# A change to a kernel

A Trainium2 kernel in raw Bass. Each change is traced through the code before it is run; then its result is given, and at the end why.

## The inputs

From the reference program:

~~~python
D_MODEL = 1024
BATCH = 1
SEQ = 512
DEPTH = 1
EPS = 1e-6
NEG_INF = -1e30
FORCE_SCORE = 1e4
N_BRANCH = 3
GMLP_WIDTH = 1024
GMLP_GROUPS = 4
GMLP_GROUP_DIM = GMLP_WIDTH // GMLP_GROUPS
GMLP_CHUNK = 128
NSA_HEADS = 16
NSA_KV_GROUPS = 4
NSA_HEAD_DIM = 64
NSA_HPG = NSA_HEADS // NSA_KV_GROUPS
NSA_Q_WIDTH = NSA_HEADS * NSA_HEAD_DIM
NSA_KV_WIDTH = NSA_KV_GROUPS * NSA_HEAD_DIM
CMP_BLOCK = 32
CMP_STRIDE = 16
CMP_HIDDEN = 256
SEL_BLOCK = 64
SEL_TOP_N = 16
WINDOW = 512
NSA_Q_CHUNK = 64
RNN_WIDTH = 1024
RNN_HEADS = 16
RNN_HEAD_DIM = RNN_WIDTH // RNN_HEADS
CONV_WIDTH = 4
LRU_C = 8.0
D_FF = -(-8 * D_MODEL // (3 * 256)) * 256
IN_SPLITS = (GMLP_WIDTH, GMLP_WIDTH, NSA_Q_WIDTH, 6 * NSA_KV_WIDTH, N_BRANCH * NSA_HEADS, RNN_WIDTH, RNN_WIDTH, N_BRANCH * D_MODEL)
D_IN = sum(IN_SPLITS)
DEPTH_2 = 2
HEAD_DIM = 64
N_HEADS_A = 8
N_HEADS_B = 8
N_KV_HEADS_B = 2
DILATED_BRANCHES = ((128, 1), (512, 4), (2048, 16))
WINDOW_B = 128
REL_BUCKETS = 32
RWKV_HEAD = 64
def setup_inputs(seed=0):
    out = dict(first_inputs(seed))
    for name, value in second_inputs(seed + 1).items():
        if name != "x":
            out[name + "_2"] = value
    return out
def setup_inputs(seed=0):
    import zlib
    import numpy as np
    out = dict(_drawn_inputs(seed))
    spreads = {}
    factors = {'gmlp_ln_b': 2.707,
     'nsa_pe_k': 8.0,
     'rnn_ba': 4.947,
     'rnn_bx': 3.595,
     'attn_sink_2': 8.0,
     'rk_gn_w_2': 2.744,
     'rk_gn_b_2': 6.57,
     'rk_w1_2': 6.127,
     'rk_w2_2': 5.954}
    for name, (base, spread) in spreads.items():
        noise = np.random.default_rng([zlib.crc32(name.encode()), seed]).standard_normal(out[name].shape)
        drawn = base * np.exp(spread * noise) if base else spread * noise
        out[name] = __import__('jax').numpy.asarray(drawn.astype(out[name].dtype))
    for name, factor in factors.items():
        out[name] = (out[name] * factor).astype(out[name].dtype)
    return out
~~~

## The kernel

This version passes the check below. Parts that the changes do not touch are left out, as marked.

~~~python
import math
import numpy as np
import concourse.bass as bass
from concourse import mybir
F32 = mybir.dt.float32
F32R = mybir.dt.float32r
BF16 = mybir.dt.bfloat16
ALU = mybir.AluOpType
ACT = mybir.ActivationFunctionType
AX = mybir.AxisListType
P = 128
S = 512
D = 1024
NB = D // P
QT = S // P
# ... lines 16 to 41 left out
GROUPS = (("w_v", "w_u", "w_q", "w_kv"), ("w_vt",), ("w_rg", "w_xr", "w_mb0", "w_mb1", "w_mb2", "w_o"),
          ("w_fi0", "w_fo0", "w_fi1", "w_fo1"), ("w_a2", "w_va"), ("w_ao",), ("w_m100", "w_m200", "w_m101", "w_m201"),
# ... lines 44 to 48 left out
STREAM += [("w_a2", 14 * 1024), ("w_va", 4096), ("w_ao", 8192)]
# ... lines 50 to 91 left out
    def at(self, *event):
        if self.counting:
            return self.values.get(event)
        return self.values[event]
# ... lines 96 to 98 left out
    def wait_ge(self, mark):
        if mark is None or self.signals.counting:
            return
        sem, value = mark
        if self.met.get(sem.name, 0) < value:
            self.met[sem.name] = value
            self.e.wait_ge(sem, value)
# ... lines 106 to 122 left out
def memory(nc, I, out):
    g = Core()
    g.I, g.out, g.sig = I, out, Signals(nc)
    g.at = g.sig.at
# ... lines 127 to 131 left out
    g.bank_of, g.bank_last, g.turn, g.rotating = {}, {}, 0, ROT
    def area(name, at, n, dtype=F32):
# ... lines 134 to 167 left out
    g.vec, at = {}, 0
# ... lines 169 to 180 left out
    L.hs = pair("h", W0, NB * S)
# ... lines 182 to 192 left out
    L.pre.nx, L.pre.out, L.pre.next_gain, L.pre.parts, L.pre.turned = "pre_mix", by_tokens(L.yB), L.yC[:, 0:2, :].rearrange(
        "p a b -> p (a b)"), L.hs, None
# ... lines 195 to 215 left out
    a = Shelf("compressed", W0 + 3 * NB * S + 4 * S, 4 * S)
    L.hid = a.take3(4, P)
    L.kc = a.take3(4, 2 * NCMP)
    L.w2 = a.take(4 * 64).rearrange("p (a b c) -> p a b c", a=2, b=2)
    a = Shelf("nsa_heads", SLOT0, 6 * UNIT)
    L.PT = [a.take(S) for _ in range(4)]
    late = [a.take(S) for _ in range(2)]
    L.PT += [a.take(S) for _ in range(2)] + [L.yC[:, j, :] for j in range(4, 8)] + late
    a.take(UNIT)
    L.PC = [a.take(S) for _ in range(2)]
    assert SPLIT0["w_rg"] % 3 == 0
    L.Pc = L.yC[:, 0:4, :].rearrange("p a b -> p (a b)")[:, 0:QT * 16 * NCMP].rearrange(
        "p (q h n) -> p q h n", q=QT, n=NCMP)
    a = Shelf("rglru", W1, END - W1)
    L.xc, L.ii = a.take3(NB, S), a.take3(NB, S)
    a.take(NB * S)
    L.rr, L.gl = three(x_area, S), L.yC
    gate_at = W1 + a.top
    L.bda, L.bdx = a.take3(NB, 64), a.take3(NB, 64)
    L.a2 = a.take(S)
    L.xs = [a.take(S + 3) for _ in range(2)]
    L.c8, L.hb = a.take(NB), a.take(2 * NB)
    L.sp_t = a.take3(6, NB)
    high = [area(f"y_hi{j}", at, NB * S, F32R) for j, at in enumerate((W1 + 2 * NB * S, W1))]
    low = [area(f"y_lo{j}", at, NB * S, F32R) for j, at in enumerate([W0 + c * NB * S for c in (2, 3, 4)] + [W1 + NB * S])]
    L.ys = [[high[c % 2], low[c]] for c in range(4)]
    L.mg = L.ii
    a = Shelf("merge", gate_at, 3 * S)
    L.gt, L.tt = [a.take(S) for _ in range(2)], a.take(S)
    F = Core()
    g.F = F
    F.hs = pair("ffn_h", W0, NB * S)
    F.prs = pair("ffn_p", W0 + 2 * NB * S, HFF * S)
    a = Shelf("ffn", W0 + 2 * NB * S + 2 * HFF * S, END - W0 - 2 * NB * S - 2 * HFF * S)
    F.sg, F.px = ([a.take(S) for _ in range(2)] for _ in range(2))
    ffn_out, ffn_gains = a.take3(QT, D), a.take(2 * D)
    A = Core()
    g.A = A
    A.hs = pair("attn_h", W0, NB * S)
    W2 = W0 + 2 * NB * S
    a = Shelf("attn", W2, 2 * NB * S + 6 * S + QT * S + QT * P + 16)
    A.qT, A.kT, A.kb = a.take3(NB, S), a.take3(4, S), a.take3(2, S)
    A.VA, A.VB = a.take3(QT, S), a.take3(QT, P)
    outs = W2 + a.top
    a.take(NB * S)
    A.sink, A.below = a.take(8), a.take(8)
    W2B = W2 + a.size
    a = Shelf("attn_late", W0, 2 * NB * S)
    late = [a.take3(QT, S) for _ in range(4)]
    a = Shelf("attn_heads", W2B, 2 * QT * S + (ATT_SLOTS - 12) * S + 3 * 2 * 8 * QT)
    A.Pb = [a.take3(QT, S) for _ in range(2)] + late
    A.PT = [a.take(S) for _ in range(ATT_SLOTS - 12)]
    A.nm = a.take(3 * 2 * 8 * QT).rearrange("p (n h c q) -> p n h c q", n=3, h=2, q=QT)
    a = Shelf("attn_in", W2B + 2 * QT * S, 3 * 1024 + 16 + S)
    A.oh, A.tab, A.bv, A.mask, A.vbT = a.take(1024), a.take(16), a.take(1024), a.take(1024), a.take(S)
    a = Shelf("attn_bias", W2B + 2 * QT * S + a.size, 6 * 896)
    A.BT = [a.take(896) for _ in range(6)]
    A.late_PT = [a.ap[:, j * S:(j + 1) * S] for j in range(8)]
    a = Shelf("attn_slots", SLOT0, 12 * S)
    A.PT += [a.take(S) for _ in range(12)]
    A.os = [area("attn_o_hi", outs, NB * S, F32R), area("attn_o_lo", W2, NB * S, F32R)]
    a = Shelf("attn_out", W2B, QT * D + 2 * D)
    attn_out, attn_gains = a.take3(QT, D), a.take(2 * D)
    g.M = []
    for layer in range(2):
        M = Core()
        g.M.append(M)
        at = W0 + layer * 2 * NB * S
        M.hs = pair(f"mlp{layer}_h", at, NB * S)
        M.hids = pair(f"mlp{layer}_p", at + 2 * NB * S, HMLP * S)
        a = Shelf(f"mlp{layer}", W0 if layer else W0 + 2 * NB * S + 2 * HMLP * S, 2 * NB * S)
        M.relu, M.square = ([a.take(S) for _ in range(2)] for _ in range(2))
        M.out, M.gains = a.take3(QT, D), a.take(2 * D)
    R = Core()
    g.R = R
    a = Shelf("rwkv", W0, 3 * NB * S + 4 * S)
    R.kv = a.take(2 * NB * S).rearrange("p (a b s) -> p a b s", a=2, s=S)
    R.rT = a.take3(NB, S)
    R.kT, R.vT = R.kv[:, 0], R.kv[:, 1]
    R.hT = R.vT
    R.lw, R.la = a.take(S), a.take(S)
    R.tg = a.take3(2, S)
    W3 = W0 + a.size
    R.mixes = [pair(f"mix{j}", W3 + 2 * j * NB * S, NB * S) for j in range(2)]
    a = Shelf("rwkv_in", W3 + 4 * NB * S, 48 + 3 * S)
    a.take(48)
    R.raw = [a.take(S) for _ in range(3)]
    R.small = pair("mix_small", W3 + 4 * NB * S + a.size, 3 * S)
    R.kept = three(x_area, S)
    a = Shelf("rwkv_own", W3 + 4 * NB * S + 48 + 3 * S + 2 * 3 * S, 48 + QT * P)
    R.own, R.scaled = a.take(48), a.take3(QT, P)
    R.diag = area("rwkv_diag", W0, 3 * len(ON_PE) * P).rearrange("p (k a f) -> p k a f", a=3, f=P)
    R.AR = [g.slots[(PIECE0["w_ro"] + (j + 1) % 3) % RING].rearrange("p (d c a t) -> p d c a t", d=2, a=2, t=CH) for j in range(3)]
    R.BR = [x_area[:, 2048 * j:2048 * (j + 1)].rearrange("p (a u t) -> p a u t", a=2, t=CH) for j in range(2)]
    a = Shelf("scan_a", SLOT0, 3 * UNIT)
    R.LK = a.take(2048).rearrange("p (a u t) -> p a u t", a=2, t=CH)
    R.X = a.take3(2 * NCH, CH)
# ... lines 313 to 355 left out
    L.t = outcome("merge", ("w_o",), NB, "pre_ffn", "w_fi0", by_tokens(L.yA), L.yB[:, 0:4, :].rearrange("p a b -> p (a b)"), F.hs,
                  stage="merge")
    F.t = outcome("ffn", ("w_fo0", "w_fo1"), HFF, "attn", "w_a2", ffn_out, ffn_gains, A.hs, F.sg, stage="ffn")
    A.t = outcome("attn_out", ("w_ao",), NB, "mlp0", "w_m100", attn_out, attn_gains, g.M[0].hs, stage="attn_out")
    M = g.M[0]
    M.t = outcome("mlp0_out", ("w_m200", "w_m201"), HMLP, "rwkv", "w_rr", M.out, M.gains, None, M.relu, R.hT)
    R.t = outcome("rwkv_out", ("w_ro",), NB, "mlp1", "w_m110", rwkv_out, rwkv_gains, g.M[1].hs, stage="rwkv_out")
# ... lines 363 to 365 left out
def cols(parts, k):
    return [p[:, k * S:(k + 1) * S] for p in parts]
def bank(g, pe, key, i=None):
    if i is None:
        i = g.turn % g.rotating
        g.turn += 1
# ... lines 372 to 376 left out
def filled(g, lane, key):
    lane.wait_ge(g.at("filled", key))
    return g.psum[g.bank_of[key]]
# ... lines 380 to 401 left out
def act_unit(g, act, s):
# ... lines 403 to 407 left out
    elif before_in_ring(s) >= 0:
# ... lines 409 to 418 left out
def gemm_steps(name, kt, blocks):
    last = GROUP_END[GROUP_OF[name]]
    for nb in blocks:
        late = []
        for n in range(nb * kt, (nb + 1) * kt):
            if n % 8 == 7 and SPLIT0[name] + n // 8 + 3 < last:
                if n < (nb + 1) * kt - 1:
                    yield "unit", SPLIT0[name] + n // 8 + 3
                else:
                    late = [("unit", SPLIT0[name] + n // 8 + 3)]
        yield "block", nb
        yield from late
def token_steps(name, sets):
    last = GROUP_END[GROUP_OF[name]]
    for n in range(sets):
        for k in range(1, NB, 2):
            s = SPLIT0[name] + (n * NB + k) // 2 + 3
            if k == NB - 1:
                for qt in range(QT):
                    yield "block", (n, qt)
            if s < last:
                yield "unit", s
def pe_gemm(g, pe, name, kt, blocks, part, ready, reads=False, after=None):
    for nb in blocks:
        key = (name, nb)
        ps = bank(g, pe, key)
        for k in range(kt):
            n = nb * kt + k
            s = SPLIT0[name] + n // 8
            hi, lo = (q[:, (n % 8) * P:(n % 8 + 1) * P] for q in halves(g, s))
            xh, xl = part(nb, k)
            pe.wait_ge(g.at("high", s))
            pe.wait_ge(g.at("low", s))
            for event in ready(nb, k):
                pe.wait_ge(g.at(*event))
            pe.e.matmul(ps[:, :], hi, xh, start=k == 0, stop=False, skip_group_check=True)
            pe.e.matmul(ps[:, :], hi, xl, start=False, stop=False, skip_group_check=True)
            m = pe.e.matmul(ps[:, :], lo, xh, start=False, stop=k == kt - 1, skip_group_check=True)
            if k == kt - 1:
                m.then_inc(*pe.up("pe_block", ("filled", key)))
            elif n % 8 == 7 or (reads and nb == blocks[-1]):
                m.then_inc(*pe.up("pe_part"))
            if n % 8 == 7:
                pe.mark("unit_read", s)
            if reads and nb == blocks[-1]:
# ... lines 464 to 470 stand in the diff
        else:
            banks = [g.psum[g.bank_of[(name, (0, qt))]] for qt in range(QT)]
        for k in range(0 if n else begun, NB):
            s = SPLIT0[name] + (n * NB + k) // 2
            hi, lo = (q[:, (k % 2) * 512:(k % 2) * 512 + 512] for q in halves(g, s))
            pe.wait_ge(g.at("high", s))
            pe.wait_ge(g.at("low", s))
            for qt, ps in enumerate(banks):
                for event in ready(k, qt):
                    pe.wait_ge(g.at(*event))
                xh, xl = (p[:, qt * P:(qt + 1) * P] for p in part(k))
                pe.e.matmul(ps[:, :], xh, hi, start=k == 0, stop=False, skip_group_check=True)
                pe.e.matmul(ps[:, :], xh, lo, start=False, stop=False, skip_group_check=True)
                m = pe.e.matmul(ps[:, :], xl, hi, start=False, stop=k == NB - 1, skip_group_check=True)
                if k == NB - 1:
                    m.then_inc(*pe.up("pe_block", ("filled", (name, (n, qt)))))
                elif k % 2 == 1 and qt == QT - 1:
# ... lines 488 to 493 stand in the diff
ON_PE = (4, 5, 6, 7)
def by_pe(c, k):
    return c == 0 and k in ON_PE
def out_steps(name, kt, last):
    for f in range(2 * kt):
        s = SPLIT0[name] + f // 2 + 3
        if f % 2 and s < GROUP_END[GROUP_OF[name]]:
            yield "unit", s
        if f == kt - 1 or (f == 2 * kt - 1 and not last):
            for q in range(QT):
                yield "block", (f // kt, q)
def seam_steps(name, kt):
    last = SPLIT0[name] + kt - 1
    apart = {kt - 6: last, kt - 4: last + 1, kt - 2: last + 2} if kt == NB else {kt - 3: last, kt + 1: last + 1, kt + 2: last + 2}
    for f in range(2 * kt - 8):
        s = SPLIT0[name] + f // 2 + 3
        if f % 2 and s < last:
            yield "unit", s
        if f in apart:
            yield "unit", apart[f]
        if f == kt - 1:
            for q in range(QT):
                yield "block", (0, q)
def half_of(n):
    return slice(n * 512, n * 512 + 512)
def pe_out_product(g, pe, ps, name, kt, n, k, q, part, ready, last):
    f = n * kt + k
    s = SPLIT0[name] + f // 2
    hi, lo = (w[:, half_of(f % 2)] for w in halves(g, s))
    xh, xl = (x[:, q * P:(q + 1) * P] for x in part(k))
    pe.wait_ge(g.at("high", s))
    pe.wait_ge(g.at("low", s))
    for event in ready(k):
        pe.wait_ge(g.at(*event))
    pe.e.matmul(ps[:, :], xh, hi, start=k == 0, stop=False, skip_group_check=True)
    pe.e.matmul(ps[:, :], xh, lo, start=False, stop=False, skip_group_check=True)
    m = pe.e.matmul(ps[:, :], xl, hi, start=False, stop=k == last, skip_group_check=True)
    if k == last:
        m.then_inc(*pe.up("pe_block", ("filled", (name, (n, q)))))
    elif f % 2 and q == QT - 1:
        m.then_inc(*pe.up("pe_part"))
    if f % 2 and q == QT - 1:
        pe.mark("unit_read", s)
def pe_seam_gemm(g, pe, name, kt, part, ready, t):
    banks = [bank(g, pe, (name, (0, q))) for q in range(QT)]
    for k in range(kt):
        for q in range(QT):
            pe_out_product(g, pe, banks[q], name, kt, 0, k, q, part, ready, kt - 1)
    banks = [bank(g, pe, (name, (1, q))) for q in range(QT)]
    for k in range(kt - 8):
        for q in range(QT):
            pe_out_product(g, pe, banks[q], name, kt, 1, k, q, part, ready, kt - 3)
    for q in range(QT):
        for k in (kt - 8, kt - 7, kt - 6, kt - 5, kt - 2, kt - 1, kt - 4, kt - 3):
            pe_out_product(g, pe, banks[q], name, kt, 1, k, q, part, ready, kt - 3)
# ... lines 549 to 551 left out
def pe_half_block(g, pe, t, nb, half):
    key, s, at = (t.next, nb), SPLIT0[t.next] + nb, 2 * P * half
# ... lines 554 to 556 left out
    for k in range(NB):
        hi, lo = (w[:, k * P:(k + 1) * P] for w in halves(g, s))
        xh, xl = (x[:, at:at + 2 * P] for x in cols(t.parts, k))
# ... lines 560 to 578 left out
def pe_out_gemm(g, pe, name, kt, part, ready, t=None):
    for n in range(2):
        banks = [bank(g, pe, (name, (n, q))) for q in range(QT)]
        late = LATE if t and n else 0
        for k, q in [(k, q) for k in range(kt - late) for q in range(QT)] + [(k, q) for q in range(QT) for k in range(kt - late, kt)]:
            if late and t.nx and q == QT - 1 and k in (kt - late + 2, kt - 1):
# ... lines 585 to 588 left out
            xh, xl = (x[:, q * P:(q + 1) * P] for x in part(k))
            pe.wait_ge(g.at("high", s))
            pe.wait_ge(g.at("low", s))
            for event in ready(k):
# ... lines 593 to 599 left out
            elif f % 2 and q == QT - 1:
# ... lines 601 to 642 left out
def turned_part(t, part, q, c):
    return part.rearrange("p (k t) -> p k t", t=S)[:, 4 * c:4 * c + 4, q * P:(q + 1) * P]
def act_turned(g, act, t, q, columns=(0, 1)):
    if t.turned is not None:
        for c in range(2):
            drain_copy(g, act, ("turned", t.nx, q, c), t.turned[:, 4 * c:4 * c + 4, q * P:(q + 1) * P], turned_block(g, act, t, q, c),
# ... lines 649 to 656 left out
def turned_events(nx, k):
    return [(part, (nx, q, k // 4)) for q in range(QT) for part in ("part_high", "part_low")]
# ... lines 659 to 676 left out
def act_out(g, act, t):
# ... lines 678 to 683 left out
    for q in range(QT):
        act_out_square(g, act, t, 1, q)
        act_out_root(g, act, t, q)
        if not t.nx:
            continue
# ... lines 689 to 733 left out
def dve_seam(g, dve, t, steps):
    for what, i in steps:
        if what == "unit":
            low_unit(g, dve, i)
        elif t.junk:
# ... lines 739 to 754 left out
def dve_out(g, dve, t):
    for what, i in out_steps(t.last, t.kt, True):
        if what == "unit":
            low_unit(g, dve, i)
        elif t.junk:
# ... lines 760 to 787 left out
def first_part_copies(g, lane, t):
    for what, i in out_steps(t.weights[0], t.kt, False):
        if what == "unit":
            act_unit(g, lane, i) if lane.name == "act" else low_unit(g, lane, i)
        elif turns(i[1]) == lane.name:
            key = (t.weights[0], i)
            drain_copy(g, lane, key, t.out[:, i[1], half_of(i[0])], filled(g, lane, key)[:, :], ("first_part", t.name, *i))
def high_part(g, act, key, src, part):
    act.e.activation(part[0], src, ACT.Copy).then_inc(*act.up("act_part_high", ("part_high", key)))
def low_part(g, lane, key, src, part):
    lane.wait_ge(g.at("part_high", key))
    lane.e.tensor_tensor(part[1], src, part[0].bitcast(F32), ALU.subtract).then_inc(
# ... lines 800 to 802 left out
def drain_copy(g, lane, key, dst, src, *events, last=True):
    events = events + ((("drained", key),) if last else ())
    if lane.name == "act":
        return lane.e.activation(dst, src, ACT.Copy).then_inc(*lane.up("act_drained", *events))
    return lane.e.tensor_copy(dst, src).then_inc(*lane.up("dve_drained", *events))
def turns(nb):
    return "act" if nb % 2 else "dve"
def part_of(parts):
    return lambda nb, k: cols(parts, k)
def pe_first_products(g, pe, q):
# ... lines 813 to 816 left out
    for part in ("part_high", "part_low"):
        pe.wait_ge(g.at(part, ("pre_mix", q, 0)))
    for k in range(2):
        hi, lo = (w[:, half_of(k)] for w in halves(g, s))
        xh, xl = (x[:, q * P:(q + 1) * P] for x in cols(L.hs, k))
# ... lines 822 to 825 left out
def pe_front(g, pe):
# ... lines 827 to 829 left out
    g.turn += 2 * QT
# ... lines 831 to 833 left out
    pe_token_gemm(g, pe, "w_v", 2, lambda k: cols(L.hs, k), lambda k, q: [(part, ("pre_mix", q, k // 4)) for part in ("part_high", "part_low")],
                  begun=2)
    pe.wait_ge(g.at("consts"))
    pe.wait_ge(g.at("bdm"))
    pe_gemm(g, pe, "w_u", NB, range(NB), part_of(L.hs), lambda nb, k: ())
# ... lines 839 to 847 left out
def act_front(g, act):
# ... lines 849 to 865 left out
    for what, i in token_steps("w_v", 2):
        if what == "unit":
            act_unit(g, act, i)
            continue
        half, qt = i
# ... lines 871 to 873 left out
    for what, i in gemm_steps("w_u", NB, range(NB)):
        if what == "unit":
            act_unit(g, act, i)
            continue
# ... lines 878 to 888 left out
def dve_front(g, dve):
# ... lines 890 to 909 left out
        for qt in range(QT):
# ... lines 911 to 917 left out
    for qt in range(QT):
        dve.e.tensor_scalar(L.V[:, qt, :], L.V[:, qt, :], st[:, qt, 0:1], None, ALU.subtract).then_inc(
            *dve.up("dve_ln", ("centred", qt)))
    for what, i in gemm_steps("w_u", NB, range(NB)):
        if what == "unit":
            low_unit(g, dve, i)
            continue
# ... lines 925 to 944 left out
    L, I = g.L1, g.I
# ... lines 946 to 959 left out
def pe_nsa_in(g, pe):
    L = g.L1
    pe_gemm(g, pe, "w_q", NB, range(NB), part_of(L.hs), lambda nb, k: ())
    pe_gemm(g, pe, "w_kv", NB, range(7), part_of(L.hs), lambda nb, k: ())
# ... lines 964 to 966 left out
    for k in range(NB):
        xh, xl = cols(L.hs, k)
# ... lines 969 to 973 left out
    pe_gemm(g, pe, "w_kv", NB, range(7, 8), part_of(L.hs), lambda nb, k: ())
    ps = bank(g, pe, "gates_t")
    pe.wait_ge(g.at("drained", "gates"))
    for qt in range(QT):
# ... lines 978 to 993 left out
def act_nsa_in(g, act):
    L = g.L1
    fence(g, act, "front")
    for what, i in gemm_steps("w_q", NB, range(NB)):
        if what == "unit":
            act_unit(g, act, i)
        elif turns(i) == "act":
# ... lines 1001 to 1006 left out
    for what, i in gemm_steps("w_kv", NB, range(8)):
        if what == "unit":
            act_unit(g, act, i)
        elif turns(i) == "act":
            for n, (dst, src) in enumerate(kv_parts(L, i, filled(g, act, ("w_kv", i)))):
                drain_copy(g, act, ("w_kv", i), dst, src, last=n == 3)
# ... lines 1013 to 1016 left out
def dve_nsa_in(g, dve):
    L = g.L1
    fence(g, dve, "front")
    for what, i in gemm_steps("w_q", NB, range(NB)):
        if what == "unit":
            low_unit(g, dve, i)
        elif turns(i) == "dve":
# ... lines 1024 to 1026 left out
    for what, i in gemm_steps("w_kv", NB, range(8)):
        if what == "unit":
            low_unit(g, dve, i)
        elif turns(i) == "dve":
            for n, (dst, src) in enumerate(kv_parts(L, i, filled(g, dve, ("w_kv", i)))):
                drain_copy(g, dve, ("w_kv", i), dst, src, last=n == 3)
            if i == 6:
                drain_copy(g, dve, "gates", L.gT[0:48, :], filled(g, dve, "gates")[0:48, :])
    end(g, dve, "nsa_in")
def pool_nsa_in(g, pool):
    L, I = g.L1, g.I
# ... lines 1038 to 1056 left out
def pe_compress(g, pe):
# ... lines 1058 to 1091 left out
    for qt in range(QT):
# ... lines 1093 to 1097 left out
    pe_token_gemm(g, pe, "w_vt", 1, lambda k: cols(L.hs, k), lambda k, q: ())
    for i in range(3):
        pe_nsa_scores(g, pe, 1, i)
def act_compress(g, act):
# ... lines 1102 to 1113 left out
    for qt in range(QT):
        act.wait_ge(g.at("cmp_shifted", qt))
        act.e.activation(L.Pc[:, qt], L.Pc[:, qt], ACT.Exp).then_inc(*act.up("act_cmp_exp", ("cmp_exp", qt)))
    for qt in (1, 3):
        key = ("w_vt", (0, qt))
        drain_copy(g, act, key, L.VV[:, qt, :], filled(g, act, key)[:, :])
# ... lines 1120 to 1122 left out
def dve_compress(g, dve):
# ... lines 1124 to 1127 left out
    drain_copy(g, dve, "kc", L.kc[0:64, :, 0:NCMP], keys, last=False)
    drain_copy(g, dve, "kc", L.kc[64:128, :, NCMP:2 * NCMP], keys, ("kc_ready",))
    for i in range(3):
        dve_nsa_maxima(g, dve, 0, i)
    drain_copy(g, dve, "vc", L.vcS[0:NCMP, :, :], filled(g, dve, "vc")[0:NCMP, 0:256].rearrange("p (a b) -> p a b", b=64), ("vc_ready",))
    dve.wait_ge(g.at("cneg_loaded"))
    for qt in range(QT):
# ... lines 1135 to 1139 left out
    for qt in range(QT):
# ... lines 1141 to 1150 left out
    for qt in range(QT):
        dve_compress_weights(g, dve, qt)
    for qt in (0, 2):
        key = ("w_vt", (0, qt))
        drain_copy(g, dve, key, L.VV[:, qt, :], filled(g, dve, key)[:, :])
# ... lines 1156 to 1176 left out
    at = 0
# ... lines 1178 to 1200 left out
    key = nsa_split(m)
# ... lines 1202 to 1204 left out
    key = nsa_split(m)
    if key:
        low_part(g, dve, key, *nsa_operand(g, key))
def pe_nsa_scores(g, pe, n, i):
# ... lines 1209 to 1215 left out
    for qt, at in score_blocks(i):
# ... lines 1217 to 1219 left out
    for qt, at in score_blocks(i):
        w = (qt + 1) * P
        if hh >= 2:
# ... lines 1223 to 1227 left out
            continue
# ... lines 1229 to 1236 left out
        for kt, at in weight_blocks(i):
# ... lines 1238 to 1247 left out
    for kt, at in weight_blocks(i):
# ... lines 1249 to 1258 left out
        for qt in range(QT):
# ... lines 1260 to 1271 left out
    for qt in range(QT):
# ... lines 1273 to 1297 left out
        for qt, at in score_blocks(i):
# ... lines 1299 to 1301 left out
def pt_copy(g, lane, n, i, par):
# ... lines 1303 to 1305 left out
    key = ("pt", n, i, par)
    drain_copy(g, lane, key, pt_slot(g, n, i, par)[:, 0:w], filled(g, lane, key)[:, 0:w], key)
def cpt_copy(g, lane, hh, par):
    if hh:
        lane.wait_ge(g.at("cpt_read", hh - 1))
    key = ("cpt", hh, par)
    drain_copy(g, lane, key, g.L1.PC[par][0:NCMP, :], filled(g, lane, key)[0:NCMP, :], key)
def act_nsa(g, act):
    L = g.L1
    for n, (hh, br) in enumerate(NSA_JOBS):
# ... lines 1316 to 1318 left out
        for i in range(3):
# ... lines 1320 to 1328 left out
            if br == 0 and hh and i == 1:
                drain_copy(g, act, ("o", hh - 1), L.yB[:, hh - 1, :], filled(g, act, ("o", hh - 1))[:, :])
        act_nsa_split(g, act, n + 4)
    act_unit(g, act, first_units("w_rg")[1])
    drain_copy(g, act, ("o", NB - 1), L.yB[:, NB - 1, :], filled(g, act, ("o", NB - 1))[:, :])
# ... lines 1334 to 1339 left out
        for qt, at in score_blocks(i):
# ... lines 1341 to 1354 left out
    for qt in range(2):
# ... lines 1356 to 1386 left out
        for qt in (3, 2):
# ... lines 1388 to 1402 left out
def pe_rglru(g, pe):
# ... lines 1404 to 1407 left out
    g.rotating, g.turn = ROT, HEADS_ROT
    pe_gemm(g, pe, "w_rg", NB, range(NB), part_of(L.hs), lambda nb, k: ())
    pe_gemm(g, pe, "w_xr", NB, range(NB), part_of(L.hs), lambda nb, k: (), after=after)
# ... lines 1411 to 1416 left out
        at = j * NB + nb
# ... lines 1418 to 1431 left out
def act_rglru(g, act):
# ... lines 1433 to 1437 left out
    for what, i in gemm_steps("w_rg", NB, range(NB)):
        if what == "unit":
            act_unit(g, act, i)
            continue
        act.e.activation(L.gl[:, i, :], filled(g, act, ("w_rg", i))[:, :], ACT.Gelu_apprx_tanh).then_inc(
            *act.up("act_rg", ("rg", i), ("drained", ("w_rg", i))))
        high_part(g, act, ("y", 0, i), L.yA[:, i, :], cols(L.ys[0], i))
    act.wait_ge(g.at("xs_zero"))
    for what, i in gemm_steps("w_xr", NB, range(NB)):
        if what == "unit":
            act_unit(g, act, i)
            continue
# ... lines 1450 to 1517 left out
def dve_rglru(g, dve):
# ... lines 1519 to 1523 left out
    for what, i in gemm_steps("w_rg", NB, range(NB)):
        if what == "unit":
            low_unit(g, dve, i)
            continue
        low_part(g, dve, ("y", 0, i), L.yA[:, i, :], cols(L.ys[0], i))
    for what, i in gemm_steps("w_xr", NB, range(NB)):
        if what == "unit":
            low_unit(g, dve, i)
            continue
# ... lines 1533 to 1549 left out
    L, I = g.L1, g.I
# ... lines 1551 to 1558 left out
def pe_merge(g, pe):
# ... lines 1560 to 1563 left out
    for c in range(3):
        name = f"w_mb{c}"
        pe_gemm(g, pe, name, NB, range(2 * NB), lambda nb, k: cols(L.ys[c] if nb % 2 else L.hs, k),
                lambda nb, k: split_events(("y", c, k)) if nb % 2 else (), reads=True, after=None if c else after)
    pe_seam_gemm(g, pe, "w_o", NB, lambda k: cols(L.ys[3], k), lambda k: split_events(("y", 3, k)), L.t)
# ... lines 1569 to 1574 left out
def act_branch(g, act, c, k):
# ... lines 1576 to 1583 left out
    high_part(g, act, ("y", c, k), branch(g, c)[:, k, :], cols(g.L1.ys[c], k))
# ... lines 1585 to 1587 left out
    key = (f"w_mb{c}", 2 * n)
    act.e.activation(g.L1.gt[n % 2], filled(g, act, key)[:, :], ACT.Sigmoid).then_inc(*act.up("act_gate", ("gate", c, n), ("drained", key)))
def act_merge(g, act):
    L = g.L1
    for c in range(3):
        for what, i in gemm_steps(f"w_mb{c}", NB, range(2 * NB)):
            if what == "unit":
                act_unit(g, act, i)
                continue
# ... lines 1597 to 1612 left out
    key = (f"w_mb{c}", 2 * n + 1)
# ... lines 1614 to 1623 left out
def dve_branch(g, dve, c, k):
    low_part(g, dve, ("y", c, k), branch(g, c)[:, k, :], cols(g.L1.ys[c], k))
def dve_merge(g, dve):
    L = g.L1
    scans = {2: (0, 1, 2), 3: (3,), 4: (4, 5), 6: (6, 7)}
    for c in range(3):
        for what, i in gemm_steps(f"w_mb{c}", NB, range(2 * NB)):
            if what == "unit":
                low_unit(g, dve, i)
                continue
            if c == 0 and i == 1:
# ... lines 1635 to 1637 left out
                continue
# ... lines 1639 to 1658 left out
def pe_ffn(g, pe):
    F = g.F
    pe_gemm(g, pe, "w_fi0", NB, range(3, 2 * HFF), part_of(F.hs), lambda nb, k: ())
    pe_out_gemm(g, pe, "w_fo0", HFF, lambda k: cols(F.prs, k), lambda k: split_events(("ffn", 0, k)))
    pe.mark("ffn_read", 0)
    pe_gemm(g, pe, "w_fi1", NB, range(2 * HFF), part_of(F.hs), lambda nb, k: ())
    pe_seam_gemm(g, pe, "w_fo1", HFF, lambda k: cols(F.prs, k), lambda k: split_events(("ffn", 1, k)), F.t)
def act_ffn(g, act):
    F = g.F
    fence(g, act, "merge")
    for j in range(2):
        name = f"w_fi{j}"
        for what, i in gemm_steps(name, NB, range(2 * HFF)):
# ... lines 1672 to 1674 left out
            elif i % 2 == 0:
# ... lines 1676 to 1679 left out
            else:
# ... lines 1681 to 1683 left out
                high_part(g, act, ("ffn", j, nb), F.px[nb % 2], cols(F.prs, nb))
# ... lines 1685 to 1688 left out
def dve_ffn(g, dve):
    F = g.F
    fence(g, dve, "merge")
    for j in range(2):
        name = f"w_fi{j}"
        for what, i in gemm_steps(name, NB, range(2 * HFF)):
            nb = i // 2
            if what == "unit":
                low_unit(g, dve, i)
            elif i % 2 == 1:
                ps = filled(g, dve, (name, i))
                dve.wait_ge(g.at("silu", j, nb))
                if nb >= 2 or j:
                    before = (j, nb - 2) if nb >= 2 else (j - 1, HFF - 2 + (nb + HFF) % 2)
                    for event in split_events(("ffn",) + before):
                        dve.wait_ge(g.at(*event))
                dve.e.tensor_tensor(F.px[nb % 2], ps[:, :], F.sg[nb % 2], ALU.mult).then_inc(
                    *dve.up("dve_drained", ("drained", (name, i)), ("product", j, nb), ("silu_read", j, nb)))
                low_part(g, dve, ("ffn", j, nb), F.px[nb % 2], cols(F.prs, nb))
        if j == 0:
            first_part_copies(g, dve, F.t)
    dve_seam(g, dve, F.t, seam_steps("w_fo1", HFF))
    end(g, dve, "ffn")
def pool_ffn(g, pool):
    F = g.F
    fence(g, pool, "merge")
    pool_gains(g, pool, F.t)
    pool_out(g, pool, F.t)
    end(g, pool, "ffn")
def pe_attn_in(g, pe):
    A = g.A
    def after(nb):
        if nb == 4:
            pe.wait_ge(g.at("table_loaded"))
            for half in range(2):
                ps = bank(g, pe, ("bv", half))
                pe.e.matmul(ps[0:16, :], A.tab[0:32, :], A.oh[0:32, half * 512:half * 512 + 512], start=True, stop=True,
                            skip_group_check=True).then_inc(*pe.up("pe_bias", ("filled", ("bv", half))))
    pe_gemm(g, pe, "w_a2", NB, range(3, 14), part_of(A.hs), lambda nb, k: (), after=after)
    g.turn = 1
    for nb in range(13):
        pe.wait_ge(g.at("drained", ("w_a2", nb)))
    for i in range(QT):
        pe_attn_scores(g, pe, 0, i)
    ps = bank(g, pe, "vb")
    pe.wait_ge(g.at("drained", ("w_a2", 13)))
# ... lines 1735 to 1743 stand in the diff
    A = g.A
    fence(g, act, "ffn")
    for what, i in gemm_steps("w_a2", NB, range(14)):
        if what == "unit":
            act_unit(g, act, i)
        elif turns(i) == "act":
            ps = filled(g, act, ("w_a2", i))
            if i < 8:
                act.e.activation(A.qT[:, i, :], ps[:, :], ACT.Copy, scale=0.125).then_inc(
                    *act.up("act_drained", ("drained", ("w_a2", i))))
            else:
                drain_copy(g, act, ("w_a2", i), A.kT[:, i - 8, :] if i < 12 else A.vbT, ps[:, :])
    for i in range(QT):
        act_attn_exps(g, act, 0, i)
# ... lines 1758 to 1767 stand in the diff
    fence(g, dve, "ffn")
    for what, i in gemm_steps("w_a2", NB, range(14)):
        if what == "unit":
            low_unit(g, dve, i)
        elif i == 5:
            dve_attn_rows(g, dve)
        elif turns(i) == "dve":
            ps = filled(g, dve, ("w_a2", i))
            if i < 8:
                dve.e.tensor_scalar(A.qT[:, i, :], ps[:, :], 0.125, None, ALU.mult).then_inc(
                    *dve.up("dve_drained", ("drained", ("w_a2", i))))
                continue
            if i < 12:
                drain_copy(g, dve, ("w_a2", i), A.kT[:, i - 8, :], ps[:, :])
                continue
            for gi in range(2):
                for c in range(2):
                    drain_copy(g, dve, ("w_a2", i), A.kb[64 * c:64 * c + 64, gi, :], ps[64 * gi:64 * gi + 64, :],
                               last=gi == 1 and c == 1)
    for i in range(QT):
        dve_attn_scores(g, dve, 0, i)
    drain_copy(g, dve, "vb", A.VB, filled(g, dve, "vb")[:, :].rearrange("p (a b) -> p a b", b=P))
    for what, i in token_steps("w_va", 1):
        if what == "unit":
            low_unit(g, dve, i)
# ... lines 1793 to 1803 stand in the diff
    dve.wait_ge(g.at("table_loaded"))
    dve.e.tensor_scalar(A.below, A.sink, -1.0, None, ALU.mult).then_inc(*dve.up("dve_sink"))
    for half in range(2):
        at = half_of(half)
        ps = filled(g, dve, ("bv", half))
        dve.e.tensor_tensor(A.bv[0:16, at], ps[0:16, :], A.mask[0:16, at], ALU.add).then_inc(
            *dve.up("dve_drained", ("drained", ("bv", half)), ("bv",)))
def pool_attn_in(g, pool):
    A, I = g.A, g.I
    fence(g, pool, "ffn")
    for dst, src in ((A.oh[0:32, :], I["onehot"][:, :]), (A.tab[0:32, :], I["rel_table"][:, :]), (A.mask[0:16, :], I["distance"][:, :]),
                     (A.sink, I["sink"][0, :].partition_broadcast(P))):
        pool.e.dma_start(dst, src).then_inc(*pool.up("table_landed", ("table_loaded",), by=16))
    pool.wait_ge(g.at("bv"))
    pool.e.dma_start(I["scratch"][:, :], A.bv[0:16, :]).then_inc(*pool.up("bv_landed", ("bv_stored",), by=16))
    pool.wait_ge(g.at("bv_stored"))
    pool.wait_ge(g.at("unit_read", SPLIT0["w_a2"] + 1))
    for n in range(3):
        pool_attn_bias(g, pool, n)
    end(g, pool, "attn_in")
def keys(n, qt):
    return (0, S) if n < 4 else (max(0, (qt - 1) * P), min(S, (qt + 2) * P))
def queries(n, kt):
    qs = [qt for qt in range(QT) if keys(n, qt)[0] <= kt * P < keys(n, qt)[1]]
    return qs, qs[0] * P, (qs[-1] + 1) * P
def attn_sets(n):
    return ((0,), (1,), (2,), (3,)) if n < 4 else ((0, 3), (1,), (2,))
def attn_blocks(n, i):
    return side_by_side(attn_sets(n)[i], lambda q: keys(n, q)[1] - keys(n, q)[0]) if i < len(attn_sets(n)) else ()
def attn_slot(g, n, i, par):
    late = (n - NB + 2) * 6 + 2 * i + par - 4
    return g.A.late_PT[late] if late >= 0 else g.A.PT[(8 * n + 2 * i + par) % ATT_SLOTS]
def pe_attn_scores(g, pe, n, i):
    A = g.A
    if not attn_blocks(n, i):
        return
    K = A.kT[:, n, :] if n < 4 else A.kb[:, (n - 4) // 2, :]
    banks = [bank(g, pe, ("ascore", n, i, par)) for par in range(2)]
    for qt, at in attn_blocks(n, i):
        a0, a1 = keys(n, qt)
        for par, ps in enumerate(banks):
            rows = slice(64 * par, 64 * par + 64)
            m = pe.e.matmul(ps[:, at:at + a1 - a0], A.qT[rows, n, qt * P:(qt + 1) * P], K[rows, a0:a1], start=at == 0, stop=True,
                            skip_group_check=True)
    m.then_inc(*pe.up("pe_score", ("filled", ("ascore", n, i, 0)), ("filled", ("ascore", n, i, 1))))
def pe_attn_transposes(g, pe, n, i):
    for par in range(2):
        ps = bank(g, pe, ("apt", n, i, par))
        for kt, at in attn_blocks(n, i):
            for j, qt in enumerate(queries(n, kt)[0]):
                m = pe.e.transpose(ps[:, at + j * P:at + (j + 1) * P], g.A.Pb[2 * (n % 3) + par][:, qt, kt * P:(kt + 1) * P], g.ident)
        m.then_inc(*pe.up("pe_pt", ("filled", ("apt", n, i, par))))
    if i == len(attn_sets(n)) - 1:
# ... lines 1857 to 1862 stand in the diff
        _, a0, a1 = queries(n, kt)
        for par in range(2):
            V = A.VA[:, kt, (2 * n + par) * 64:(2 * n + par) * 64 + 64] if n < 4 else A.VB[:, kt, (n - 4) // 2 * 64:(n - 4) // 2 * 64 + 64]
            m = pe.e.matmul(o[64 * par:64 * par + 64, a0:a1], V, attn_slot(g, n, i, par)[:, at:at + a1 - a0], start=kt == 0, stop=False,
# ... lines 1867 to 1874 stand in the diff
        pe.wait_ge(g.at("aweights_high", n))
        o, sets = bank(g, pe, ("ao", n), 6 + n % 2), len(attn_sets(n))
        for i in range(QT):
            if i < sets:
                pe_attn_transposes(g, pe, n, i)
            if n + 2 < NB:
                pe_attn_scores(g, pe, n + 2, i)
            if 0 < i <= sets:
                pe_attn_values(g, pe, n, i - 1, o)
        if sets == QT:
            pe_attn_values(g, pe, n, QT - 1, o)
        pe.mark("filled", ("ao", n))
    end(g, pe, "attn")
def act_attn_exps(g, act, n, i):
    A = g.A
    m = A.nm[:, n % 3]
    for qt, _ in attn_blocks(n, i):
        a0, a1 = keys(n, qt)
        for par in range(2):
            pb = A.Pb[2 * (n % 3) + par][:, qt, a0:a1]
            act.wait_ge(g.at("amaximum", n, i))
            act.e.activation(pb, pb, ACT.Exp, bias=m[:, par, 1, qt:qt + 1], accum_out=m[:, par, 2, qt:qt + 1]).then_inc(
                *act.up("act_exp", ("aexp", n)))
    if n >= 4 and i == 2:
        for par in range(2):
            h = 2 * (n - 4) + par
            act.e.activation(m[:, par, 3, :], m[:, par, 1, :], ACT.Exp, bias=A.sink[:, h:h + 1]).then_inc(*act.up("act_exp", ("aexp", n)))
def apt_copy(g, lane, n, i, par):
    if n >= 2:
        lane.wait_ge(g.at("apt_read", n - 2, min(i, len(attn_sets(n - 2)) - 1)))
    if n >= NB - 2:
        for m in range(NB - 3, NB):
            lane.wait_ge(g.at("bias_read", m))
    key = ("apt", n, i, par)
    w = sum(keys(n, kt)[1] - keys(n, kt)[0] for kt in attn_sets(n)[i])
    drain_copy(g, lane, key, attn_slot(g, n, i, par)[:, 0:w], filled(g, lane, key)[:, 0:w], key)
def attn_part(g, lane, n):
    return ("w_ao", n), filled(g, lane, ("ao", n))[:, :], cols(g.A.os, n)
def dve_attn_low(g, dve, n):
    low_part(g, dve, *attn_part(g, dve, n))
    dve.mark("drained", ("ao", n))
def act_attn(g, act):
    A = g.A
    for n in range(NB):
        for i in range(QT):
            for par in range(2 if i < len(attn_sets(n)) - 1 else 1 if i == len(attn_sets(n)) - 1 else 0):
                apt_copy(g, act, n, i, par)
            if i and n + 2 < NB:
                act_attn_exps(g, act, n + 2, i - 1)
            elif 0 < n < NB - 1:
                act_attn_exps(g, act, n + 1, QT - 1)
# ... lines 1926 to 1933 left out
def dve_attn_scores(g, dve, n, i):
    A = g.A
    for par in range(2):
        for qt, at in attn_blocks(n, i):
            a0, a1 = keys(n, qt)
            w, off = a1 - a0, 384 - qt * P + a0
            ps = filled(g, dve, ("ascore", n, i, par))
            dve.wait_ge(g.at("bias", n, par))
            if n >= 3:
                dve.wait_ge(g.at("aweights_read", n - 3))
            events = (("drained", ("ascore", n, i, par)), ("bias_read", n)) if qt == attn_sets(n)[i][-1] else ()
            dve.e.tensor_tensor_reduce(A.Pb[2 * (n % 3) + par][:, qt, a0:a1], ps[:, at:at + w],
                                       A.BT[2 * (n % 3) + par][:, 896 - off - w:896 - off][:, ::-1], 1.0, -3e38, ALU.add, ALU.max,
                                       A.nm[:, n % 3, par, 0, qt:qt + 1]).then_inc(*dve.up("dve_biased", *events))
    if attn_blocks(n, i):
        qs = attn_sets(n)[i]
        m = A.nm[:, n % 3, :, :, qs[0]::3][:, :, :, 0:len(qs)]
        dve.wait_ge(dve.newest)
        if n < 4:
            dve.e.tensor_scalar(m[:, :, 1], m[:, :, 0], -1.0, None, ALU.mult).then_inc(*dve.up("dve_maximum", ("amaximum", n, i)))
        else:
            below = A.below[:, 2 * (n - 4):2 * (n - 4) + 2].unsqueeze(2).broadcast_to((P, 2, len(qs)))
            dve.e.scalar_tensor_tensor(m[:, :, 1], m[:, :, 0], -1.0, below, ALU.mult, ALU.min).then_inc(
                *dve.up("dve_maximum", ("amaximum", n, i)))
def dve_attn_factors(g, dve, n):
    A = g.A
# ... lines 1960 to 1967 left out
    A = g.A
# ... lines 1969 to 1971 left out
def dve_attn(g, dve):
    for n in range(NB):
        sets = len(attn_sets(n))
        soon = {0: (0, 1), 1: (2,)} if n >= 3 else {0: (0,), 1: (1,), 2: (2,)}
        for i in range(QT):
# ... lines 1977 to 1980 left out
            if i == sets - 1:
                apt_copy(g, dve, n, i, 1)
            if n + 2 < NB:
                dve_attn_scores(g, dve, n + 2, i)
# ... lines 1985 to 2004 left out
    A = g.A
# ... lines 2006 to 2014 left out
def pe_attn_out(g, pe):
    A = g.A
    g.rotating = ROT
    pe_seam_gemm(g, pe, "w_ao", NB, lambda k: cols(A.os, k), lambda k: split_events(("w_ao", k)), A.t)
def act_attn_out(g, act):
    A = g.A
# ... lines 2021 to 2024 left out
    A = g.A
# ... lines 2026 to 2034 left out
def pe_mlp(g, pe, layer):
    M = g.M[layer]
    for j in range(2):
        pe_gemm(g, pe, f"w_m1{layer}{j}", NB, range(0 if j else 3, HMLP), part_of(M.hs), lambda nb, k: ())
        pe_out_gemm(g, pe, f"w_m2{layer}{j}", HMLP, lambda k: cols(M.hids, k), lambda k: split_events(("hid", layer, j, k)),
# ... lines 2040 to 2042 left out
def act_mlp(g, act, layer):
    M, nm = g.M[layer], f"mlp{layer}"
    fence(g, act, MLP_AFTER[layer])
    for j in range(2):
        name = f"w_m1{layer}{j}"
        for what, i in gemm_steps(name, NB, range(HMLP)):
            if what == "unit":
                act_unit(g, act, i)
                continue
# ... lines 2052 to 2058 left out
            high_part(g, act, ("hid", layer, j, i), M.square[i % 2], cols(M.hids, i))
# ... lines 2060 to 2074 left out
def dve_mlp(g, dve, layer):
# ... lines 2076 to 2079 left out
    for j in range(2):
        name = f"w_m1{layer}{j}"
        for what, i in gemm_steps(name, NB, range(HMLP)):
            if what == "unit":
                low_unit(g, dve, i)
                continue
# ... lines 2086 to 2091 left out
            low_part(g, dve, ("hid", layer, j, i), x, cols(M.hids, i))
# ... lines 2093 to 2119 left out
def mix_parts(g, c, k):
    return cols(g.R.mixes[WIDE[c][1]], k) if c in WIDE else cols(g.R.small, k % 3)
# ... lines 2122 to 2125 left out
def pe_side_gemm(g, pe, name, blocks, part, ready, after=None):
    banks = [bank(g, pe, (name, nb)) for nb in blocks]
    for k in range(NB):
        for nb, ps in zip(blocks, banks):
            hi, lo = (q[:, k * P:(k + 1) * P] for q in halves(g, SPLIT0[name] + nb))
            xh, xl = part(k)
            pe.wait_ge(g.at("high", SPLIT0[name] + nb))
            pe.wait_ge(g.at("low", SPLIT0[name] + nb))
            for event in ready(k):
# ... lines 2135 to 2140 left out
            elif nb == blocks[-1]:
# ... lines 2142 to 2145 left out
    key, h, d = ("mix_bank", k), g.R.hT[:, k, :], g.R.diag[:, ON_PE.index(k)]
# ... lines 2147 to 2158 left out
def pe_rwkv_in(g, pe, first):
    for k in ON_PE:
        pe_mix_half(g, pe, k, 1)
    for c, (name, _) in WIDE.items():
        part, ready = (lambda k: mix_parts(g, c, k)), (lambda k: split_events(("mix", c, k)))
        if c == 0:
            pe_side_gemm(g, pe, name, range(2), part, ready)
        pe_gemm(g, pe, name, NB, range(2 if c == 0 else 0, NB), lambda nb, k: part(k), lambda nb, k: ready(k),
# ... lines 2167 to 2171 left out
def act_mix_own(g, act, c, k):
    R, m = g.R, 8 * c + k
    for qt in range(QT):
# ... lines 2175 to 2177 left out
        before = (c, k - 3) if k >= 3 else ({2: 0, 3: 2}.get(c), (6, 7, 5)[k])
        if before[0] is not None:
            act.wait_ge(g.at("part_low", ("mix",) + before))
    elif c == 1:
# ... lines 2182 to 2190 left out
        before = (c, k - 3) if k >= 3 else ({4: 1, 5: 4}.get(c), (6, 7, 5)[k])
# ... lines 2192 to 2197 left out
    for qt in range(QT):
# ... lines 2199 to 2215 left out
def act_wide_block(g, act, c, nb):
# ... lines 2217 to 2219 left out
    drain_copy(g, act, (name, nb), {0: g.R.rT, 2: g.R.kT, 3: g.R.vT}[c][:, nb, :], filled(g, act, (name, nb))[:, :])
    if nb < NB - 1 and wide_unit(name, nb) is not None:
        act_unit(g, act, wide_unit(name, nb))
def act_rwkv_in(g, act, first):
# ... lines 2224 to 2231 left out
    for c, (name, _) in WIDE.items():
# ... lines 2233 to 2254 left out
        for what, i in gemm_steps(name, NB, range(n)):
            if what == "unit":
                act_unit(g, act, i)
                continue
# ... lines 2259 to 2303 left out
    R, I = g.R, g.I
# ... lines 2305 to 2348 left out
def pe_to_heads(g, pe, key, left, right, cross=0):
# ... lines 2350 to 2419 left out
        at = slice(8 * d + b, 8 * d + b + 1)
# ... lines 2421 to 2450 left out
def dve_head(g, dve, b):
# ... lines 2452 to 2489 left out
    elif b == 0:
# ... lines 2491 to 2503 left out
def pool_head(g, pool, b):
# ... lines 2505 to 2507 left out
    elif b == 0:
# ... lines 2509 to 2541 left out
def act_rows(g, act, b):
# ... lines 2543 to 2550 left out
    for d in range(2):
        for e in range(2):
            key = ("tbk", b, d, e)
            drain_copy(g, act, key, (R.TB, R.TK)[e][o][:, 8 * d:8 * d + 8, :], packed(filled(g, act, key)[:, :]), key)
            yield
    for h in range(2):
        key = ("tv", b, h)
        drain_copy(g, act, key, by_two(R.TV[o], h), packed(filled(g, act, key)[:, 0:256]), key)
# ... lines 2559 to 2624 left out
def act_middle(g, act, b):
    R, o = g.R, b % 2
    def whole(name, dst, d, level):
        key = (name, b, level, d)
        drain_copy(g, act, key, dst[:, 8 * d:8 * d + 8, :], packed(filled(g, act, key)[:, :]), key)
    def both(key, place):
        for j in range(2):
            k = key + (j,)
            drain_copy(g, act, k, place(j), packed(filled(g, act, k)[:, :]), k)
# ... lines 2634 to 2705 left out
def pe_advance(g, pe, b):
    R, o = g.R, b % 2
    AR, BR, XT, G1, TB, TK, TV = R.AR[b % 3], R.BR[o], R.XT[o], R.G1[o], R.TB[o], R.TK[o], R.TV[o]
    before, answer, change = ([g.psum[4 + k][:, j * CH:(j + 1) * CH] for k in range(2)] for j in range(3))
# ... lines 2710 to 2715 left out
    for i in range(NCH):
        at = [(d, (i, NCH - 1 - i)[d]) for d in range(2)]
# ... lines 2718 to 2727 left out
        elif b:
# ... lines 2729 to 2765 left out
    before, answer, change = (steps[:, :, j * CH:(j + 1) * CH] for j in range(3))
# ... lines 2767 to 2812 left out
def y_part(g, b):
    return ("w_ro", b), g.R.rT[:, b, :], cols(g.R.ys, b)
def act_tail(g, act, b):
# ... lines 2816 to 2823 left out
    for d in range(2):
# ... lines 2825 to 2829 left out
        elif b:
# ... lines 2831 to 2903 left out
def pe_ro(g, pe, n, k, q, first, last):
    R, f = g.R, n * NB + k
    key, s = ("w_ro", (n, q)), SPLIT0["w_ro"] + f // 2
    ps = bank(g, pe, key, 4 * n + q) if k == first else g.psum[4 * n + q]
    hi, lo = (w[:, half_of(f % 2)] for w in halves(g, s))
    xh, xl = (x[:, q * P:(q + 1) * P] for x in cols(R.ys, k))
# ... lines 2910 to 2967 left out
def pe_rwkv_out(g, pe):
# ... lines 2969 to 2985 left out
    g.turn = 0
# ... lines 2987 to 3007 left out
def act_gate_copy(g, act, b, d):
    key = ("o_gate", b, d)
    drain_copy(g, act, key, g.R.gates[b][:, d, :], filled(g, act, key)[:, :], ("gate_kept", b, d))
# ... lines 3011 to 3284 left out
def program(nc, I, out):
# ... lines 3286 to 3290 left out
    g.bank_last, g.turn, g.rotating = {}, 0, ROT
# ... lines 3292 to 3338 left out
def _layout(x):
# ... lines 3340 to 3366 left out
    o["w_va"] = _tm(w[:, 1024:1536])
# ... lines 3368 to 3399 left out
    I = {n: nc.dram_tensor(f"in_{n}", a.shape, mybir.dt.from_np(a.dtype), kind="ExternalInput").ap()
         for n, a in arrays.items()}
# ... lines 3402 to 3407 left out
~~~

## The check

Each version is built for the chip and then run in the instruction-level simulator with its race detector on. The run must end, and the outputs must be finite and agree with the reference within bounds. A version can fail by a data race, a semaphore race, a deadlock, NaN or inf, wrong values, a read of memory that it has not written, or a refusal by the build. The simulator fills memory that was never written with NaN and refuses most reads of bytes that still belong to an earlier tile. The race detector takes semaphore waits and drains, with what follows from them, as order. Queue order serves between TensorE's matmuls and transposes, except in the row-tile case below; on another engine it does not order a compute instruction's write after an earlier compute instruction's read, whatever the distance. It also counts as data races, when nothing orders them, two engines on one PSUM bank and 32-partition quadrant, reads included; two matmuls from different row tiles of one tiling mode into one bank and quadrant; and two Pool instructions in which different Q7 cores both read or both write the same 16 partitions, the cores being counted from each operand's start partition. A wait on an engine's compute instruction covers its earlier compute instructions. Most reads of SBUF or PSUM bytes last written under another tensor's name are refused, padding included.

## Change 1, to the kernel above

~~~diff
--- before.py
+++ after.py
@@ -464,7 +464,7 @@
                 pe.mark("read", name, k)
         if after:
             after(nb)
-def pe_token_gemm(g, pe, name, sets, part, ready, begun=0):
+def pe_token_gemm(g, pe, name, sets, part, ready, begun=0, between=None):
     for n in range(sets):
         if n or not begun:
             banks = [bank(g, pe, (name, (n, qt))) for qt in range(QT)]
@@ -488,6 +488,8 @@
                     m.then_inc(*pe.up("pe_part"))
             if k % 2 == 1:
                 pe.mark("unit_read", s)
+            if between:
+                between(k)
 GAINS = {"pre_mix": 0, "merge": 1, "pre_ffn": 2, "ffn": 3, "attn": 4, "attn_out": 5, "mlp0": 6, "mlp0_out": 7, "rwkv": 8, "rwkv_out": 9,
          "mlp1": 10, "mlp1_out": 11}
 LATE = 6
@@ -1735,9 +1737,12 @@
     for qt in range(QT):
         m = pe.e.transpose(ps[:, qt * P:(qt + 1) * P], A.vbT[:, qt * P:(qt + 1) * P], g.ident)
     m.then_inc(*pe.up("pe_bias", ("filled", "vb")))
-    pe_token_gemm(g, pe, "w_va", 1, lambda k: cols(A.hs, k), lambda k, q: ())
-    for i in range(QT):
-        pe_attn_scores(g, pe, 1, i)
+    def between(k):
+        if k in (2, 4):
+            g.turn = 6
+            for i in (k - 2, k - 1):
+                pe_attn_scores(g, pe, 1, i)
+    pe_token_gemm(g, pe, "w_va", 1, lambda k: cols(A.hs, k), lambda k, q: (), between=between)
     g.rotating, g.turn = HEADS_ROT, 0
     end(g, pe, "attn_in")
 def act_attn_in(g, act):
@@ -1758,10 +1763,11 @@
     for what, i in token_steps("w_va", 1):
         if what == "unit":
             act_unit(g, act, i)
-        elif turns(i[1]) == "act":
-            drain_copy(g, act, ("w_va", i), A.VA[:, i[1], :], filled(g, act, ("w_va", i))[:, :])
-    for i in range(QT):
-        act_attn_exps(g, act, 1, i)
+            continue
+        act_attn_exps(g, act, 1, i[1])
+    for qt in (1, 3):
+        key = ("w_va", (0, qt))
+        drain_copy(g, act, key, A.VA[:, qt, :], filled(g, act, key)[:, :])
     end(g, act, "attn_in")
 def dve_attn_in(g, dve):
     A = g.A
@@ -1793,11 +1799,11 @@
     dve_attn_factors(g, dve, 0)
     for qt in range(QT - 1):
         dve_attn_weighted(g, dve, 0, qt)
+    for i in range(QT):
+        dve_attn_scores(g, dve, 1, i)
     for qt in (0, 2):
         key = ("w_va", (0, qt))
         drain_copy(g, dve, key, A.VA[:, qt, :], filled(g, dve, key)[:, :])
-    for i in range(QT):
-        dve_attn_scores(g, dve, 1, i)
     end(g, dve, "attn_in")
 def dve_attn_rows(g, dve):
     A = g.A
@@ -1857,6 +1863,9 @@
         pe.mark("aweights_read", n)
 def pe_attn_values(g, pe, n, i, o):
     A = g.A
+    if n == i == 0:
+        for qt in range(QT):
+            pe.wait_ge(g.at("drained", ("w_va", (0, qt))))
     for par in range(2):
         pe.wait_ge(g.at("apt", n, i, par))
     for kt, at in attn_blocks(n, i):
@@ -1867,8 +1876,6 @@
                             skip_group_check=True)
     m.then_inc(*pe.up("pe_value", ("apt_read", n, i)))
 def pe_attn(g, pe):
-    for qt in range(QT):
-        pe.wait_ge(g.at("drained", ("w_va", (0, qt))))
     pe.wait_ge(g.at("drained", "vb"))
     for n in range(NB):
         pe.wait_ge(g.at("aweights_low", n))
~~~

### Trace

1. The hunks, in order.
 - `pe_token_gemm` gains `between=None`. After each k, past the `unit_read` mark, it calls `between(k)`.
 - `pe_attn_in`: job 1's scores move from after the `w_va` product into it, at k=2 (i=0,1) and k=4 (i=2,3), with `g.turn = 6` each time. This touches the PSUM banks, `A.qT`, `A.kT` and the `ascore` keys.
 - `act_attn_in`: job 1's exps take the place of the block steps. The copies of `A.VA` for qt 1 and 3 follow them.
 - `dve_attn_in`: `dve_attn_scores(1, i)` moves ahead of the copies for qt 0 and 2. It writes `A.Pb[2]`, `A.Pb[3]` and `A.nm`.
 - `pe_attn_values` gets the four `drained w_va` waits when n == i == 0, and `pe_attn` loses them.

2. Banks. `ROT` is in omitted lines. The fixed banks `4 * n + q` and `6 + n % 2` point to eight banks, so 8 is used here. After `g.turn = 1`, the four scores of job 0 take banks (1,2), (3,4), (5,6), (7,0). `vb` takes 1, and the four `w_va` blocks take 2, 3, 4, 5. At k=2, turn 6 gives (6,7) for i=0 and (0,1) for i=1. At k=4, turn 6 gives (6,7) for i=2 and (0,1) for i=3. No score lands in the open accumulation groups in banks 2 to 5, so `start=at == 0` cannot clear their bits. The PSUM page of the Trainium skill says that such a clear covers only the output's own bank on the quadrants it writes. Within a job, par 0 and par 1 go to different banks, so the two row tiles do not share one.

3. Does PE hang at k=4? The second use of banks 6 and 7 needs `drained` for `("ascore", 1, 0, par)`, and that of banks 0 and 1 needs (1,1); the body of `bank` is partly omitted, and this is its evident wait on the last holder. DVE reaches those after job 0's scores, the `vb` copy, the token units, `dve_attn_factors(0)` and three weighted calls. In `token_steps("w_va", 1)` the product has four units, so k=1 yields `SPLIT0 + 3`, while k=3, 5, 7 yield indices at or past the group end and are skipped. That unit follows the ring slot that PE reads at k=0 and 1, ahead of `between(2)`. DVE's printed list no longer waits on a `w_va` block before job 1's scores. ACT does exps 0, then the one unit, then exps 1, which need `amaximum` from DVE. No cycle shows in the printed lines.

4. ACT and the indices. `i` is `(0, qt)` for a block, so `act_attn_exps(g, act, 1, i[1])` covers i = 0..3 once each. The odd copies come later with their own `filled`. `drained` for `w_va` qt 0 and 2 is signalled by DVE, and for 1 and 3 by ACT. The first reader of `A.VA` is `pe_attn_values(0, 0)`, which now carries all four waits, so the values stay ordered.

5. What ordered DVE's writes of job 1 before the change? The old order was
 `for qt in (0, 2): ... filled(g, dve, key)` and then `dve_attn_scores(g, dve, 1, i)`.
 Waiting on `filled ("w_va", (0, 2))` covered the PE stream up to qt 2 of k=7. The new order drops that wait, so the target buffers need their addresses.

6. `A.hs = pair("attn_h", W0, NB * S)` puts a high and a low half in 2 * NB * S elements from W0. The probes are
 `a = Shelf("attn_late", W0, 2 * NB * S)`, `late = [a.take3(QT, S) for _ in range(4)]`, and
 `A.Pb = [a.take3(QT, S) for _ in range(2)] + late`.
 So `Pb[2]` is W0 .. W0+4S and `Pb[3]` is W0+4S .. W0+8S. `pair` is not printed, but its size NB * S per half and the neighbouring placements put chunk k of the first half at W0 + k*S. So `Pb[2][:, qt, :]` is chunk qt and `Pb[3][:, qt, :]` is chunk 4+qt of `A.hs`. Which half comes first does not matter, since both halves of every chunk are read.

7. Who reads these? The product is `pe_token_gemm(g, pe, "w_va", 1, lambda k: cols(A.hs, k), ...)`. For each k it reads `xh` and `xl` of chunk k for all four qt. Hence chunks 3 to 7 are still unread when `between(2)` runs.

8. First trip of DVE's job 1, i=0. `attn_blocks(1, 0)` gives qt=0 with a0=0, a1=512. Par 0 writes `Pb[2][:, 0, 0:512]`, chunk 0. PE read chunk 0 at k=0, before the scores of k=2 whose increment DVE waits on, so this write is ordered. Par 1 writes `Pb[3][:, 0, 0:512]`, chunk 4.
 Is chunk 4 read before it? PE reads it at k=4, after the score (1,0) increment. DVE's waits are
 `filled(g, dve, ("ascore", n, i, par))` and `dve.wait_ge(g.at("bias", n, par))`; `n >= 3` is false for the third.
 `filled` is met by the score matmul after k=2, and `bias` comes from pool loads of `A.BT`. Neither covers PE's k=4 matmuls. In the other direction, PE's k=4 matmuls come before the bank waits in `between(4)`, and `ready` returns `()`; the `high` and `low` waits concern unit `SPLIT0 + 2`, which was split earlier. So the DVE write and the PE reads of chunk 4 are unordered both ways.

9. Middle trip, i=1: par 0 writes chunk 1 (already read) and par 1 writes chunk 5. `between(4)` then waits for (1,1) to drain before it reuses banks 0 and 1, and PE goes on to k=5. It then reads chunk 5 holding job 1's scores, under the name `attn_h`, although the bytes were last written as `attn_late`. That is ordered and certain, but it comes later than the chunk 4 conflict. Last trips: i=2 and i=3 write chunks 2, 3 (read already) and 6, 7, which race with k=6 and k=7. ACT's in-place exps on `Pb[3]` add further accesses to the same bytes.

10. Could an omitted line order this? `dve_attn_factors(0)` and `dve_attn_weighted(0, qt)` are partly omitted. They would need to wait on PE's k=4 reads, and the only PE events in that stretch are the `unit_read` of odd k and `filled w_va`. A wait for the end of k=4 that came before (1,0) would not serve job 0's `Pb[0]` and `Pb[1]`, which lie in `attn_heads`. No printed line gives it a reason.

11. Weighing. The first conflict met is DVE's write of `Pb[3][:, 0]` against PE's k=4 reads of `A.hs`: no semaphore relates them on any schedule, so the race detector should report it. Reading foreign bytes at k=5 is certain but later. At k=4 it could come with the race if DVE is early. Wrong `VA` values would follow from either. Banks, progress and the moved waits close. The forecast is a data race, with the foreign-name read as the second candidate.

Verdict before the run: it fails with a data race (chance of passing: 3 in 100).

### Result

The version failed with a data race.

~~~text
RaceCondition: Single-core race (core 0)
WRITE(attn_late_92) without proper synchronization with prior op READ(attn_h_hi_89) which is PE instruction #5993, but this WRITE is only synchronized with PE instructions through #5978.
Prior Instruction I-7184 :  PE Matmult wait:S[dve_unit_low]>=188 out=[dt.float32@bank2_set:[[512, 128], [1, 512]]] in=[dt.float32r@weights_hi_52_set+1024:[[3072, 128], [1, 512]], dt.float32r@attn_h_hi_89_set+2048:[[4096, 128], [1, 128]]] start_tensor_calc=False stop_tensor_calc=False tile_size=(128, 128) tile_position=(0, 0) 
Current Instruction I-24336 : DVE TENSOR_TENSOR_REDUCE_ADD_MAX wait:S[bias_landed11]>=16 out=[dt.float32@attn_late_92_set+2048:[[8192, 128], [1, 512]], dt.float32@attn_heads_93_set+6240:[[6336, 128], [1, 1]]] in=[dt.float32@bank7_set:[[512, 128], [1, 512]], dt.float32@attn_bias_95_set+3199:[[5376, 128], [-1, 512]], -300000000000000000000000000000000000000, 1] isa_opcode=174 verify=True op_name=TENSOR_TENSOR_REDUCE_ADD_MAX rd1_en=True subdim=0 shape=CustomDveShape.TTSS imm2=0.0 row=1 perf_max=0 stateful=False 
~~~

## Trying a fix

Step 8 found this fault: DVE's I-24336 writes `attn_late_92+2048`, `Pb[3][:, 0]`, while PE's I-7184 reads chunk 4 at `attn_h_hi_89+2048`; DVE is synchronized through PE #5978, short of #5993. Job 1 needs tiles over chunks PE has finished, without later waits that would block `between(4)`.

~~~diff
--- before.py
+++ after.py
@@ -264,5 +264,5 @@
     late = [a.take3(QT, S) for _ in range(4)]
     a = Shelf("attn_heads", W2B, 2 * QT * S + (ATT_SLOTS - 12) * S + 3 * 2 * 8 * QT)
-    A.Pb = [a.take3(QT, S) for _ in range(2)] + late
+    A.Pb = [a.take3(QT, S) for _ in range(2)] + [late[j] for j in (0, 2, 1, 3)]
     A.PT = [a.take(S) for _ in range(ATT_SLOTS - 12)]
     A.nm = a.take(3 * 2 * 8 * QT).rearrange("p (n h c q) -> p n h c q", n=3, h=2, q=QT)
~~~

Job 1 now takes elements 0 to 4S and 8S to 12S: chunks 0 to 3 of the high half and, if `pair` places the low half next, of the low half. Set i overwrites chunk i, read by k=3 at the latest; scores 0 and 1 follow k=2, scores 2 and 3 follow k=4. Job 2 takes the other tiles after the product. Space is unchanged. Left-out users of `A.Pb` and a hidden second fault remain risks. Chance of passing: 88 in 100.

The patched version passed the check.

The pass confirms that reordering the list `late` is enough and that job 1's scores may stay at k=2 and 4. It does not show `pair`'s body, on which the forecast's low half rests, and the patched version was not run on a chip. The patch cures the fault: DVE's writes now follow PE's reads of the same bytes. It adds no wait and gives up no part of the change.

## Why change 1 failed

The rule comes from the message and from the architecture page of the Trainium skill: engines run in parallel, and only semaphores order them. Before the change DVE's writes of job 1 were safe because PE issued job 1's scores after the whole `w_va` product, so the wait on a score covered all its reads. A chip could be harmed too, since nothing keeps DVE from replacing chunk 4 of `A.hs` before PE reads it.

The trace in hindsight. Steps 6 to 8 decided it. The message settles open points that had rested on the unprinted `pair` and `ROT`: the high half lies at W0, and the banks are 7 for par 1 and 2 for qt 0.

The ids fit step 8. After the last PE instruction that DVE's wait covers, score (1,1) takes two matmuls and k=3 takes twelve, so the read in conflict is the first matmul of k=4.

Step 10 is false in "the only PE events in that stretch are the `unit_read` of odd k and `filled w_va`": `between(4)` also signals the `ascore` keys of (1,2) and (1,3). DVE waits on them only after the reported write.

Step 5 names the dropped DVE wait but not the larger guard, PE's scores issued after the product.

Step 9's certain overwrite of chunk 5 rests on the left-out body of `bank`, and no run showed it. The patched version lacks it, since set 1 writes only chunk 1 of each half.

To carry over. When work is moved ahead of reads that it used to follow, as into a product loop here, map each buffer that its consumers write onto the operands still to be read, and compare those reads with the last instruction that the consumer's wait covers.
